# A change to a kernel

A Trainium2 kernel in raw Bass. Each change is traced through the code before it is run; then its result is given, and at the end why.

## The inputs

From the reference program:

~~~python
D_MODEL = 1024
BATCH = 1
SEQ = 256
DEPTH = 2
SGU_CHUNK = 128
SGU_GROUPS = 4
SGU_WIDTH = 512
SGU_GROUP_W = SGU_WIDTH // SGU_GROUPS
SSM_WIDTH = 512
SSM_GROUP = 16
SSM_GROUPS = SSM_WIDTH // SSM_GROUP
SSM_STATE = 64
DT_MIN = 0.001
DT_MAX = 0.1
ATT_HEADS = 8
HEAD_DIM = 64
ATT_WIDTH = ATT_HEADS * HEAD_DIM
MOBA_BLOCK = 256
MOBA_TOPK = 3
Q_CHUNK = 128
N_BRANCH = 3
IN_COLS = 2 * SGU_WIDTH + SSM_WIDTH + 3 * ATT_WIDTH + N_BRANCH * D_MODEL
D_FF = -(-8 * D_MODEL // (3 * 256)) * 256
DN_ALPHA = (2 * DEPTH) ** 0.25
DN_BETA = (8 * DEPTH) ** -0.25
LN_EPS = 1e-5
NEG_INF = -1e30
DEPTH_2 = 1
CTX_LEN = 256
GRID_W = 64
H_M = 8
D_HM = 64
W_M = H_M * D_HM
H_R = 8
D_HR = 64
W_R = H_R * D_HR
MIX_W = W_M + W_R
W_LORA = 64
A_LORA = 64
G_LORA = 128
CONV_K = 3
CONV_CH = 2 * W_M + 3 * W_R
SECTION_WIDTHS = (W_M, W_M, W_R, W_R, W_R, W_M, W_M, 4 * H_M, W_LORA, W_LORA, A_LORA, G_LORA)
IN_COLS_2 = sum(SECTION_WIDTHS)
CHUNK = 64
N_GROUPS = 4
E_PER_GROUP = 8
def setup_inputs(seed=0):
    out = dict(first_inputs(seed))
    for name, value in second_inputs(seed + 1).items():
        if name != "x":
            out[name + "_2"] = value
    return out
def setup_inputs(seed=0):
    import zlib
    import numpy as np
    out = dict(_drawn_inputs(seed))
    spreads = {}
    factors = {'sgu_ln_g': 5.478,
     'sgu_ln_b': 7.02,
     'sgu_b': 4.491,
     'ssm_lambda_re': 64.0,
     'ssm_lambda_im': 28.896,
     'ssm_log_dt': 27.24,
     'ssm_b_re': 37.44,
     'ssm_b_im': 35.856,
     'ssm_c_re': 23.56,
     'ssm_c_im': 30.296,
     'glu_b': 25.149,
     'm_bias_i_2': 3.523,
     'm_norm_w_2': 3.095,
     'r_kk_2': 35.754,
     'r_ka_2': 3.331,
     'r_norm_w_2': 3.056,
     'r_norm_b_2': 14.485,
     'ln2_b_2': 2.823,
     'rt_g_b_2': 4.578,
     'rt_e_b_2': 12.711}
    for name, (base, spread) in spreads.items():
        noise = np.random.default_rng([zlib.crc32(name.encode()), seed]).standard_normal(out[name].shape)
        drawn = base * np.exp(spread * noise) if base else spread * noise
        out[name] = jnp.asarray(drawn.astype(out[name].dtype))
    for name, factor in factors.items():
        out[name] = (out[name] * factor).astype(out[name].dtype)
    return out
~~~

## The kernel

This version passes the check below. Parts that the changes do not touch are left out, as marked.

~~~python
import math
from contextlib import ExitStack
import numpy as np
import concourse.bass as bass
from concourse import mybir
ALU = mybir.AluOpType
ACT = mybir.ActivationFunctionType
AX_X = mybir.AxisListType.X
F32 = mybir.dt.float32
P = 128
D = 1024
DC = D // P
T = 256
TT = T // P
DEPTH = 2
BANK = 512
# ... lines 17 to 22 left out
D_FF = 2816
FC = D_FF // P
IN_COLS = 2 * W5 + W5 + 3 * W5 + 3 * D
DN_ALPHA = (2 * DEPTH) ** 0.25
# ... lines 27 to 32 left out
W_IN_ORDER = [1, 2, 0, 3, 4, 5] + list(range(6, 12))
FFN_COLS = 256
FFN_UNITS = D_FF // FFN_COLS
W2_ROWS = 4
DMAS = {"w13": 2, "pair_in": 2, "one_in": 2}
PAIR_SLOTS = 4
W2_UNITS = -(-FC // W2_ROWS)
# ... lines 40 to 45 left out
def layer_groups():
    keys = [("v", 0), ("xT", 2), ("xT", 3), ("v", 1), ("vec", 0)] + [("ssm", i) for i in range(2)]
# ... lines 48 to 50 left out
    for n, key in enumerate((("u", 1), ("q", 0), ("q", 1))):
# ... lines 52 to 69 left out
    keys += [("mo", 0, 0), ("mo", 0, 1), ("mo", 1, 0), ("mo", 1, 1)]
# ... lines 71 to 77 stand in the diff
              ("k", 1): ("w_in", 4), ("av", 1): ("w_in", 5), ("glu", 1): ("glu_w", 0), ("br", 0, 3): ("w_a", 0),
# ... lines 79 to 81 left out
    closes |= {("f3", 0): ("w13", 0)} | {("fp", c, 3): ("w13", c) for c in range(1, FFN_UNITS)}
    return closes | {("f2", TT - 1, 1): ("w2", W2_UNITS - 1)}
# ... lines 84 to 88 left out
class Tickets:
    def __init__(self, phases, pick, n, counted=lambda ph, key: 1):
        self.at, base = {}, [0] * n
        for ph in phases:
            per = [0] * n
# ... lines 94 to 104 left out
    def value(self, key, it, ago=0):
        b, first, per = self.at[key]
        assert ago == 0 or first > ago * per, key
        return b, it * per + (first - ago * per)
class Chain:
    def __init__(self, sem, base=0, it=0, per=0):
        self.sem, self.base, self.it, self.per, self.n = sem, base, it, per, 0
    def count(self):
        self.n += 1
        return self.it * self.per + (self.base + self.n)
# ... lines 115 to 117 left out
class Kit:
    def __init__(self, nc, ctx, phases, events):
        self.closes = {g: u for ph in phases for g, u in ph.closes.items()}
        self.banks = Tickets(phases, lambda ph: ph.groups, BANKS)
# ... lines 122 to 130 left out
        sem = lambda name: ctx.enter_context(nc.semaphore(name))
# ... lines 132 to 136 left out
        self.per = dict(events)
        self.sem = {name: sem(name) for name in events}
        self.psum = ctx.enter_context(nc.psum_tensor("psum", [P, BANKS, BANK], F32))
        self.slot = ctx.enter_context(nc.sbuf_tensor("ring", [P, SLOTS, SLOT], F32))
    def bank(self, key):
        return self.psum[:, self.banks.at[key][0], :]
    def full(self, key):
        return self.used_up(self.closes[key]) if key in self.closes else self.bank_filled[self.banks.at[key][0]]
    def full_count(self, key, it=0, ago=0):
        if key in self.closes:
            return self.ring.value(self.closes[key], it, ago)[1] + 1
        return self.fills.value(key, it, ago)[1]
    def empty(self, key):
        return self.bank_drained[self.banks.at[key][0]]
    def empty_count(self, key, it=0):
        return self.banks.value(key, it)[1]
    def drained_count(self, key, it=0, ago=0):
        return self.banks.value(key, it, ago)[1] + 1
    def used_up(self, key):
        return self.slot_used[self.ring.at[key][0]]
    def free_count(self, key, it=0):
        return self.ring.value(key, it)[1]
    def landed(self, key):
        return self.slot_landed[self.ring.at[key][0]]
    def landed_count(self, key, it=0):
        _, first, per = self.landings.at[key]
        return it * (per * 16) + first * 16
    def weights(self, key, k, n):
        return self.slot[:, self.ring.at[key][0], 0:k * n].rearrange("p (k n) -> p k n", k=k)
    def slot_like(self, key, src):
        return self.weights(key, src.shape[1], src.shape[2])
    def count(self, name, it=0, n=None):
        unit = 16 if name.startswith("dma_") else 1
        n = self.per[name] if n is None else n
        return it * (self.per[name] * unit) + n * unit
LAYER_EVENTS = dict(
    dma_first=1, params_free=1, dma_params=24, dma_vrows=5, dma_ln=4, x_in=4, dt_row=1, ssm_dt=1, ssm_angle=1, ssm_trig=1, ssm_bbar=1,
# ... lines 174 to 181 stand in the diff
def layer_sync(sp, K, A):
    with sp.Fori(0, DEPTH) as l:
# ... lines 184 to 188 left out
        def load_in(c):
            sp.wait_ge(K.used_up(("w_in", c)), K.free_count(("w_in", c), l))
# ... lines 191 to 249 left out
def layer_tensor(pe, K):
# ... lines 251 to 255 left out
        bank = cols(P, 4)(K.bank(key))
# ... lines 257 to 265 left out
    for l in range(DEPTH):
# ... lines 267 to 284 left out
        def tokens(name, unit, tiles=range(TT)):
            first = unit == W_IN_ORDER[0] and 0 in tiles
# ... lines 287 to 310 left out
        bank = K.bank(("vec", 0))
# ... lines 312 to 317 left out
        bank = K.bank(("wT", 0))
# ... lines 319 to 459 left out
        for tt in range(TT):
            for hf in range(2):
                pe.wait_ge(K.landed(("w_out", hf)), K.landed_count(("w_out", hf), l))
# ... lines 463 to 472 left out
        def up(c, tokens=slice(0, T), first=True, last=True):
            both = K.weights(("w13", c), 2 * DC, FFN_COLS)
            for i, name in enumerate(("f1", "f3")):
# ... lines 476 to 478 left out
                for j in range(2):
                    for kc in range(DC):
                        ins = pe.matmul(bank[:, j, tokens], both[:, i * DC + kc, j * P:(j + 1) * P], K.xT[:, kc, tokens],
                                        start=kc == 0, stop=kc == DC - 1)
                if last:
                    ins.then_inc(K.full((name, c)), 1)
        def up_by_seven(c):
            both, sums = K.weights(("w13", c), 2 * DC, FFN_COLS), K.w13_sums[:, c % 2]
            b = lambda w, i, j: quarter(both, w, i, j)
            s1, s2, s3, s4 = (K.x_sums[:, i] for i in range(4))
            a11, a12, a22 = K.xT[:, 0:4, 0:P], K.xT[:, 4:8, 0:P], K.xT[:, 4:8, P:T]
            t2, t3, t4 = (lambda w, i=i: sums[:, i, w] for i in range(3))
            t1 = lambda w: b(w, 0, 1)
# ... lines 492 to 498 stand in the diff
                bank = K.bank(key).rearrange("p (x w n) -> p x w n", x=2, w=2)
                for x, (weights, moving) in enumerate(parts):
# ... lines 501 to 504 left out
        for tt in range(TT):
            if tt == 1:
                turn_tile("x1", "x1T", tt)
            if tt == 0:
                pe.wait_ge(K.landed(("w13", 0)), K.landed_count(("w13", 0), l))
            turned("x1T", tt)
            up(0, slice(tt * P, (tt + 1) * P), first=tt == 0, last=tt == 1)
# ... lines 512 to 538 stand in the diff
            pe.transpose(K.bank(("next", 0))[:, 0:P], K.vrows2, ident).then_inc(K.full(("next", 0)), 1)
            bank = K.bank(("next", 1))
            pe.transpose(bank[:, 0:P], K.crows[:, 0, :], ident)
            n = 9 * CONV_CHUNKS - P
            pe.transpose(bank[:, P:P + n], K.crows[0:n, 1, :], ident[0:n, 0:n]).then_inc(K.full(("next", 1)), 1)
# ... lines 544 to 549 stand in the diff
                pe.wait_ge(K.sem["x_in"], K.count("x_in", l, 2 * TT + i + 1))
                pe.wait_ge(K.empty(("next", i)), K.empty_count(("next", i), l))
                turn(("next", i), 0, i)
        for hf in range(2):
            down(W2_UNITS - 1, [(1, hf)])
        for i in range(2):
            pe.wait_ge(K.empty(("next", i)), K.drained_count(("next", i), l))
def layer_scalar(act, K):
    def turned_half(key, it, tt, i):
        act.wait_ge(K.full(key), K.full_count(key, it))
        bank = K.bank(key).rearrange("p (k n) -> p k n", k=4)
# ... lines 561 to 563 left out
    for l in range(DEPTH):
        def drain(key, dst, fn=ACT.Copy, src=lambda bank: bank, **kw):
            act.wait_ge(K.full(key), K.full_count(key, l))
            act.activation(dst, src(K.bank(key)), fn, **kw).then_inc(K.empty(key), 1)
# ... lines 568 to 571 left out
        drain(("v", 0), K.v_ln[:, 0, :], ACT.Gelu_apprx_tanh)
        turned_x("xT", 1)
        drain(("v", 1), K.v_ln[:, 1, :], ACT.Gelu_apprx_tanh)
# ... lines 575 to 580 left out
        for i in range(2):
            drain(("ssm", i), K.zssm[:, 2 * i:2 * i + 2, :], src=pairs)
        drain(("wT", 0), K.wT, src=lambda bank: bank.rearrange("p (g t) -> p g t", g=WC))
# ... lines 584 to 595 left out
        K.link_act = Chain(K.act_done, 0, l, ACT_LINKS)
# ... lines 597 to 610 left out
        for tt in range(TT):
# ... lines 612 to 617 left out
        for n in range(HEADS):
# ... lines 619 to 626 left out
            for g in GATES_WITH[n]:
                drain(("gate", g), K.gates[:, 2 * g:2 * g + 2, :], ACT.Sigmoid, src=pairs)
# ... lines 629 to 648 left out
        for tt in range(TT):
# ... lines 650 to 652 left out
        drain(("f1", 0), K.silu, ACT.Silu)
        for c in range(1, FFN_UNITS):
            if c >= 2:
                act.wait_ge(K.empty(("fp", c - 1, 1)), K.drained_count(("fp", c - 1, 1), l))
            act.wait_ge(K.full(("fp", c, 0)), K.full_count(("fp", c, 0), l))
            act.activation(K.p1, K.bank(("fp", c, 0))[:, 0:2 * P], ACT.Copy).then_inc(K.sem["p1_copied"], 1)
            act.wait_ge(K.sem["quarters"], K.count("quarters", l, c))
# ... lines 660 to 665 stand in the diff
            act.activation(K.x_std[:, tt:tt + 1], K.x_mv[:, tt, 1:2], ACT.Sqrt).then_inc(K.sem["x2_std"], 1)
            if tt == 0 and l < DEPTH - 1:
                for i in range(2):
                    turned_half(("next", i), l, 0, i)
            if tt == 0 and l == DEPTH - 1:
                second_std(act, K, 1)
def layer_gpsimd(pool, K):
    for l in range(DEPTH):
        link = Chain(K.pool_done, 0, l, POOL_LINKS)
# ... lines 675 to 679 left out
        def angles(n):
# ... lines 681 to 691 left out
            pool.tensor_tensor(angle, angle, K.pool_tmp[:, 0, :], ALU.subtract).then_inc(K.sem["angle"], 1)
# ... lines 693 to 714 left out
        for tt in range(TT):
# ... lines 716 to 724 left out
def layer_vector(dve, K):
    for l in range(DEPTH):
        link = Chain(K.dve_done, 0, l, 0)
        link.per = K.dve_links
        V, sv = K.vec, K.sv
        tt_op, ts_op = dve.tensor_tensor, dve.tensor_scalar
# ... lines 731 to 806 left out
        for tt in range(TT):
# ... lines 808 to 844 left out
        for tt in range(TT):
# ... lines 846 to 912 left out
        def second_norm(n):
            parts = [(K.nrm[:, 1, tt, :], 0, tt) for tt in range(TT)] if n == 0 else [(K.x_tok[:, n - 1, :], 1, n - 1)]
# ... lines 915 to 922 left out
            for x, s, tt in parts:
                ins = ts_op(K.nrm[:, 1 - s, tt, :], x, K.nrm_mv[:, s, tt, 0:1], K.nrm_std[:, s, tt:tt + 1], ALU.subtract, ALU.mult)
            ins.then_inc(K.sem["nrm"], 1)
        def norm(name, key, row, done):
            for tt in range(TT):
                x = K.x_tok[:, tt, :]
# ... lines 929 to 936 stand in the diff
                dve.wait_ge(K.sem["dma_ln"], K.count("dma_ln", l))
                dve.scalar_tensor_tensor(out=x, in0=x, scalar=K.x_mv[:, tt, 0:1], in1=K.ln_rows[:, row, :],
                                         op0=ALU.subtract, op1=ALU.mult).then_inc(link.sem, 1)
# ... lines 940 to 943 left out
                for hf in range(2):
                    part = slice(hf * BANK, (hf + 1) * BANK)
                    dve.scalar_tensor_tensor(out=x[:, part], in0=x[:, part], scalar=K.x_std[:, tt:tt + 1],
                                             in1=K.ln_rows[:, row + 1, part], op0=ALU.mult, op1=ALU.add).then_inc(K.sem[done], 1)
                if l == DEPTH - 1 and name == "x2":
                    dve.wait_ge(K.sem[done], K.count(done, l, 2 * TT + 2 * tt + 2))
                    second_norm(1 + tt)
        def weight_sums(c):
            dve.wait_ge(K.landed(("w13", c)), K.landed_count(("w13", c), l))
            both, sums = K.weights(("w13", c), 2 * DC, FFN_COLS), K.w13_sums[:, c % 2]
            b11, b12, b21, b22 = (quarter(both, slice(0, 2), i, j) for i in range(2) for j in range(2))
            t2, t3, t4 = (sums[:, i] for i in range(3))
            tt_op(t3, b22, b12, ALU.subtract).then_inc(link.sem, 1)
            dve.wait_ge(link.sem, link.count())
            tt_op(b12, b12, b11, ALU.subtract).then_inc(link.sem, 1)
# ... lines 959 to 965 stand in the diff
            a11, a12, a21, a22 = (K.xT[:, 4 * k:4 * k + 4, tt * P:(tt + 1) * P] for tt in range(TT) for k in range(2))
            s1, s2, s3, s4 = (K.x_sums[:, i] for i in range(4))
            tt_op(s1, a21, a22, ALU.add).then_inc(link.sem, 1)
            dve.wait_ge(link.sem, link.count())
# ... lines 970 to 976 stand in the diff
            out = K.quarters[:, n].rearrange("p w (m n) -> p m w n", m=4)
            u, v, u2 = (K.partial[:, :, i, :] for i in range(3))
            p1 = K.p1.rearrange("p (w n) -> p w n", w=2)
            if c == 1:
                dve.wait_ge(K.empty(("f3", 0)), K.drained_count(("f3", 0), l))
            elif c > 2:
                dve.wait_ge(K.sem["hidden_up"], K.count("hidden_up", l, c - 2))
            dve.wait_ge(K.sem["p1_copied"], K.count("p1_copied", l, c))
            dve.wait_ge(K.full(("fp", c, 1)), K.full_count(("fp", c, 1), l))
            tt_op(K.partial_and_first[n], banks[1], p1.unsqueeze(1).broadcast_to([P, 2, 2, P]), ALU.add).then_inc(K.empty(("fp", c, 1)), 1)
            dve.wait_ge(K.empty(("fp", c, 1)), K.drained_count(("fp", c, 1), l))
            tt_op(v, u, banks[0][:, 1], ALU.add).then_inc(K.empty(("fp", c, 0)), 1)
            dve.wait_ge(K.empty(("fp", c, 0)), K.drained_count(("fp", c, 0), l))
            dve.wait_ge(K.full(("fp", c, 2)), K.full_count(("fp", c, 2), l))
            tt_op(out[:, 2:4], v.unsqueeze(1).broadcast_to([P, 2, 2, P]), banks[2], ALU.add)
            tt_op(u2, u, banks[2][:, 1], ALU.add).then_inc(K.empty(("fp", c, 2)), 1)
            dve.wait_ge(K.empty(("fp", c, 2)), K.drained_count(("fp", c, 2), l))
            dve.wait_ge(K.full(("fp", c, 3)), K.full_count(("fp", c, 3), l))
# ... lines 995 to 1000 stand in the diff
        weight_sums(2)
        dve.wait_ge(K.empty(("f1", 0)), K.drained_count(("f1", 0), l))
        dve.wait_ge(K.full(("f3", 0)), K.full_count(("f3", 0), l))
        tt_op(K.hT[:, 0:2, :], pairs(K.silu), pairs(K.bank(("f3", 0))), ALU.mult).then_inc(K.empty(("f3", 0)), 1)
        for c in range(1, FFN_UNITS):
# ... lines 1006 to 1020 stand in the diff
HH = 8
ZS = 2
Z0 = 32
CH = 64
# ... lines 1025 to 1029 left out
EXPERTS, GROUPS_E, PER_GROUP, D_EXPERT = 32, 4, 8, 512
# ... lines 1031 to 1039 left out
STRIPS = 4
# ... lines 1041 to 1044 left out
    keys = [None] * (len(layer_groups()) % BANKS)
# ... lines 1046 to 1065 left out
LEVELS = 6
CHUNKS = S_ALL // CH
LAT = T // CH
JOINED = range(2, LEVELS - 1)
def wkv_groups():
    keys = [("vt", i) for i in range(CHUNKS // 2)]
# ... lines 1072 to 1101 left out
    keys = [(k, hp) for k in ("ym", "yv") for hp in range(HP)]
# ... lines 1103 to 1107 left out
PLACES = 64
# ... lines 1109 to 1116 left out
    keys = [("xg1", 0), ("first", 0), ("first", 1), ("in1", 0), ("putT1", 0), ("hidT1", 0), ("down1", 0)]
# ... lines 1118 to 1121 left out
    keys = [("in", 0), ("in", 1), ("hidT", 0), ("putT", 0), ("down", 0), ("hidT", 1), ("xg", 0), ("down", 1), ("xg", 1)]
# ... lines 1123 to 1167 left out
    for c, landed in enumerate(("dma_ada_0", "dma_ada_1")):
        weights = rows(A["w_ada_2"])[:, :, c * BANK:(c + 1) * BANK]
# ... lines 1170 to 1192 left out
def mid_tensor(pe, K):
    ident = K.ident
    def product(out, pairs_, last=None):
# ... lines 1196 to 1200 left out
    def strips(c, key, unit):
# ... lines 1202 to 1209 left out
        bank = K.bank(key)
        per = DC // STRIPS
# ... lines 1212 to 1231 left out
        bank = K.bank(("hT", s, q)).rearrange("p (k n) -> p k n", k=2)
# ... lines 1233 to 1240 left out
    for tt in range(TT):
# ... lines 1242 to 1257 left out
    bank = K.bank(("lw", 0))
    product(bank, [(w[:, kc, 32:160], K.hsT[:, kc, :]) for kc in range(DC)], ("lw", 0))
    pe.wait_ge(K.empty(("la", 0)), K.empty_count(("la", 0)))
    bank = K.bank(("la", 0))
    product(bank[0:64, :], [(w[:, kc, 160:224], K.hsT[:, kc, :]) for kc in range(DC)], ("la", 0))
    pe.wait_ge(K.empty(("lg", 0)), K.empty_count(("lg", 0)))
    bank = K.bank(("lg", 0))
# ... lines 1265 to 1287 left out
        bank = K.bank(("al", c))
# ... lines 1289 to 1298 left out
        bank = K.bank(("gl", i))
# ... lines 1300 to 1317 left out
        bank = K.bank(("mv", i))
# ... lines 1319 to 1323 left out
        bank = K.bank(("bs", i))
# ... lines 1325 to 1330 left out
        row, key = ("late_row", i), ("late_col", i)
# ... lines 1332 to 1336 left out
    bank = K.bank(("gT", 0))
    n = Z0 + HH
    for i in range(SB):
        ins = pe.transpose(bank[:, i * n:(i + 1) * n], K.g_row[0:n, i * P:(i + 1) * P], ident[0:n, 0:n])
# ... lines 1341 to 1365 left out
        bank = K.bank(("em", hp))
# ... lines 1367 to 1400 left out
        bank = K.bank((mean, hp))
# ... lines 1402 to 1405 left out
        bank = K.bank((var, hp))
# ... lines 1407 to 1412 left out
def second_std(act, K, n):
    act.wait_ge(K.sem["nrm_var"], K.count("nrm_var", 0, n + 1))
    std, var = ((K.nrm_std[:, 0, :], K.nrm_mv[:, 0, :, 1]) if n == 0 else
                (K.nrm_std[:, 1, n - 1:n], K.nrm_mv[:, 1, n - 1:n, 1]))
    act.activation(std, var, ACT.Sqrt).then_inc(K.sem["nrm_std"], 1)
def mid_open_scalar(act, K, l):
    for i, (dst, n) in enumerate(((K.vec2, P), (K.taps.rearrange("p t c -> p (t c)"), 9 * CONV_CHUNKS))):
# ... lines 1420 to 1426 left out
    act.wait_ge(K.link_act.sem, K.link_act.count())
# ... lines 1428 to 1434 stand in the diff
        act.wait_ge(K.full(key), K.full_count(key))
        act.activation(dst, src(K.bank(key)[parts, 0:n]), fn, **kw).then_inc(K.empty(key), 1)
    col = lambda name, i=0, n=1: K.vec2[:, VROWS[name][0] + i:VROWS[name][0] + i + n]
    for i in range(4):
        drain(("mod_row", i), K.hsT[:, i, :])
        if i == 2:
            second_std(act, K, 2)
    act.wait_ge(K.sem["mod"], K.count("mod", 0, 1))
    for s in range(2):
        for q in (0, 2):
            act.wait_ge(K.full(("hT", s, q)), K.full_count(("hT", s, q)))
            bank = K.bank(("hT", s, q))
# ... lines 1447 to 1450 left out
            ins.then_inc(K.empty(("hT", s, q)), 1)
# ... lines 1452 to 1458 left out
        ins = act.activation(K.row_t[r, :], K.row_t[r, :], ACT.Ln, bias=1.0)
    ins.then_inc(K.sem["gate_ln"], 1)
    drain(("lw", 0), K.lwT, ACT.Tanh)
    drain(("la", 0), K.laT[0:64, :], parts=slice(0, 64))
    drain(("lg", 0), K.lgT, ACT.Sigmoid, n=T)
    def centre(name, i, base, dst, n):
        act.wait_ge(K.full((name, i)), K.full_count((name, i)))
        bank = K.bank((name, i))
# ... lines 1467 to 1514 left out
    for hp in range(HP):
# ... lines 1516 to 1531 left out
        drain(("em", hp), K.guard, ACT.Exp)
        late_row(hp)
        drain(("den", hp), K.den_abs, ACT.Abs)
# ... lines 1535 to 1543 left out
def head_norm_scalar(act, K, var, squared, centred, eps, used):
# ... lines 1545 to 1549 left out
    for hp in range(HP):
        if hp >= 2:
            act.wait_ge(K.sem[used], K.count(used, 0, hp - 1))
        act.wait_ge(K.full((var, hp)), K.full_count((var, hp)))
# ... lines 1554 to 1561 stand in the diff
    pool.memset(K.head_ones, 0.0).then_inc(link.sem, 1)
# ... lines 1563 to 1572 left out
        at = 0 if z == 0 else CH - 1
        pool.memset(view[:, :, at:at + 1], 0.0).then_inc(link.sem, 1)
        pool.wait_ge(link.sem, link.count())
    pool.wait_ge(K.sem["x_in"], K.count("x_in", DEPTH))
# ... lines 1577 to 1596 left out
    K.pool_base = link.base + link.n
def modulation(dve, K, link, m, sums):
    at = VROWS["b_ada"][0] + 24 * m
# ... lines 1600 to 1603 left out
def mid_vector(dve, K):
    link = Chain(K.dve_done, K.dve_base)
    tt_op, ts_op, stt = dve.tensor_tensor, dve.tensor_scalar, dve.scalar_tensor_tensor
# ... lines 1607 to 1630 left out
    bank = K.bank(("lif", 0))
# ... lines 1632 to 1634 left out
        ins = ts_op(K.lf_row[r, :], bank[f, :], K.bias_f[f, :], None, ALU.add)
# ... lines 1636 to 1659 left out
        ins = tt_op(K.neg_m[r, :], K.neg_G[r, :], b[r, T:], ALU.subtract)
# ... lines 1661 to 1665 left out
    def conv(name, key, dst, c, base, lat_only):
        dve.wait_ge(K.full(key), K.full_count(key))
        bank = K.bank(key)
# ... lines 1669 to 1672 left out
        last = None
        for dy, dx in conv_taps():
            w = K.taps[:, 3 * (dy + 1) + dx + 1, base + c:base + c + 1]
            for ctx in ((False,) if lat_only or dy else (False, True)):
# ... lines 1677 to 1685 left out
                last = stt(out=o, in0=i, scalar=w, in1=o, op0=ALU.mult, op1=ALU.add)
# ... lines 1687 to 1710 left out
    for c in range(4):
        last = conv("rr", ("rr", c // 2), K.r_T, c, 8, True)
# ... lines 1713 to 1724 left out
    for c in range(4):
        last = conv("mk", ("mk", c), K.km, c, 4, False)
# ... lines 1727 to 1743 left out
    for c in range(4):
        last = conv("mq", ("mq", c // 2), K.qm, c, 0, True)
# ... lines 1746 to 1756 left out
        bank = K.bank(("bs", i)).rearrange("p (k n) -> p k n", k=2)
# ... lines 1758 to 1762 left out
    for hp in range(HP):
        for z in range(ZS):
            for hh in range(2):
                h = 2 * hp + hh
                dve.wait_ge(K.sem["masked"], K.count("masked", 0, turn_m(hp, z, hh)))
                for i in range(2):
                    dve.wait_ge(K.full(("qk", h, i)), K.full_count(("qk", h, i)))
                    bank = K.bank(("qk", h, i)).rearrange("p (k n) -> p k n", k=2)
                    part = K.st[:, hh, z, 2 * i:2 * i + 2, :]
# ... lines 1772 to 1795 left out
        ins = tt_op(K.mixed[:, hp, :], K.mixed[:, hp, :], K.mixed_gate[:, hp, :], ALU.mult)
# ... lines 1797 to 1801 left out
    K.dve_base = link.base + link.n
# ... lines 1803 to 1816 left out
def chunk_at(c, z):
    first = (c // LAT) * T
# ... lines 1819 to 1825 left out
def by_pair(bank, n=P):
    return bank[:, 0:HP * n].rearrange("p (u n) -> p u n", u=HP)
def by_two(bank, n=2):
# ... lines 1829 to 1833 left out
        at = chunk_at(c, z)
# ... lines 1835 to 1837 left out
        bank = by_pair(K.bank(key), n * CH)
# ... lines 1839 to 1844 left out
        for key in keys:
# ... lines 1846 to 1851 left out
        key = ("m", c, z)
        pe.wait_ge(K.empty(key), K.empty_count(key))
        bank = by_two(K.bank(key))
# ... lines 1855 to 1860 left out
        t, key = K.wkv[z], ("t1", c, z)
        pe.wait_ge(K.empty(key), K.empty_count(key))
        bank = by_two(K.bank(key))
# ... lines 1864 to 1869 left out
        key = ("vt", i)
        pe.wait_ge(K.empty(key), K.empty_count(key))
        bank = by_two(K.bank(key))
# ... lines 1873 to 1974 left out
def wkv_scalar(act, K):
# ... lines 1976 to 1981 left out
        at = chunk_at(c, z)
# ... lines 1983 to 1994 left out
    for c in range(CHUNKS):
# ... lines 1996 to 2009 left out
        for n in range(1, LEVELS):
            for z in range(ZS):
# ... lines 2012 to 2015 left out
                last = slice(1 if n == LEVELS - 1 else 0, 2)
# ... lines 2017 to 2026 left out
def wkv_vector(dve, K):
    tt_op, stt = dve.tensor_tensor, dve.scalar_tensor_tensor
    spread = lambda a: a.unsqueeze(1).broadcast_to([P, HP, *a.shape[1:]])
    def hats(c, z):
        t, at = K.wkv[z], chunk_at(c, z)
        dve.wait_ge(K.sem["decay"], turn_of(c, z))
        p = t.p[:, c % 2]
        before, upto = (p[:, :, 0:CH], p[:, :, 1:CH + 1]) if z == 0 else (p[:, :, 1:CH + 1], p[:, :, 0:CH])
# ... lines 2035 to 2042 left out
        key = ("mr", c, z)
        dve.wait_ge(K.full(key), K.full_count(key))
        ins = tt_op(t.strict_out(c, lat), by_two(K.bank(key))[:, :, 0:n, :], spread(K.masks[:, z, 0:n, :]), ALU.mult)
# ... lines 2046 to 2057 left out
        key = ("nr", c, z)
        dve.wait_ge(K.full(key), K.full_count(key))
        ins = tt_op(t.pairs_out(c, lat), by_two(K.bank(key))[:, :, 0:n, :], spread(K.masks[:, z, 0:n, :]), ALU.mult)
        ins.then_inc(K.empty(key) if lat else K.sem["pairs"], 1)
    def moved(c, z):
        t, key = K.wkv[z], ("gr", c, z)
# ... lines 2064 to 2071 left out
    def outputs(c, z):
# ... lines 2073 to 2083 left out
        if c < CHUNKS - 1:
            key = ("st", c, z)
            last = t.p[:, c % 2, :, CH:CH + 1] if z == 0 else t.p[:, c % 2, :, 0:1]
            dve.wait_ge(K.full(key), K.full_count(key))
            tt_op(t.s, by_pair(K.bank(key), CH), last.broadcast_to([P, HP, CH]), ALU.mult).then_inc(K.empty(key), 1)
    def grow(n, c, z):
        t, key, last = K.wkv[z], grown_by(n, c, z), grown_by(n - 1, c, z)
# ... lines 2091 to 2122 left out
    link = Chain(K.pool_done, K.pool_base)
# ... lines 2124 to 2143 left out
    pool.iota(K.rank, pattern=[[-1, EXPERTS]], base=EXPERTS, channel_multiplier=0, allow_small_or_imprecise_dtypes=True).then_inc(link.sem, 1)
# ... lines 2145 to 2156 left out
    K.pool_base = link.base + link.n
    pool.sem_inc(K.sem["wkv_tiles"], 1)
def tail_sync(sp, K, A):
# ... lines 2160 to 2162 left out
    def weights(kind, c):
        src = A["w_out_2"]
        sp.wait_ge(K.used_up((kind, c)), K.free_count((kind, c)))
        part = rows(src)[:, :, c * BANK:(c + 1) * BANK]
        sp.dma_start(K.slot_like((kind, c), part), part).then_inc(K.landed((kind, c)), 16)
# ... lines 2168 to 2181 left out
    for unit, sources in (("in", (A["ex_gate_2"], A["ex_up_2"])), ("down", (A["ex_down_2"],))):
        for a, dst in zip(sources, K.pair_w["pair_" + unit, 1]):
            k = a.shape[2] // P
            part = a[0, bass.ds(e, 1)].rearrange("a (p k) n -> p (a k) n", k=k)
            sp.dma_start(dst.rearrange("p (k n) -> p k n", k=k), part).then_inc(K.landed(("one_" + unit, 0)), 16)
def tail_tensor(pe, K):
    def gate_rows(i):
        pe.wait_ge(K.sem["diag"], K.count("diag", 0, i + 1))
        for hf in range(2):
# ... lines 2191 to 2198 left out
        bank = K.bank(("out2", tt, hf))
        for kc in kcs:
# ... lines 2201 to 2214 left out
        bank = K.bank(("rt", tt))
        out = bank[:, 0:GROUPS_E + EXPERTS]
        pe.matmul(out, K.ones[0:1, :], K.rt_bias[0:1, :], start=True, stop=False)
        for kc in range(DC):
# ... lines 2219 to 2223 left out
    for hf in range(2):
        pe.wait_ge(K.landed(("wo2", hf)), K.landed_count(("wo2", hf)))
    for tt in range(TT):
        for hf in range(2):
# ... lines 2228 to 2230 left out
    for tt in range(TT):
        for hf in range(2):
            out_product(tt, hf, range(DC // 2, DC)).then_inc(K.full(("out2", tt, hf)), 1)
    pe.wait_ge(K.sem["dma_rt"], K.count("dma_rt"))
    for tt in range(TT):
# ... lines 2236 to 2239 left out
    for key in (("pos", 0), ("pos", 1), ("total", 0)):
# ... lines 2241 to 2244 left out
    first = K.bank(("pos", 0))[:, EXPERTS:2 * EXPERTS]
# ... lines 2246 to 2251 left out
    for tt in range(TT):
        for hf in range(2):
# ... lines 2254 to 2265 left out
        for hf in range(2):
# ... lines 2267 to 2272 left out
    for tt in range(TT):
# ... lines 2274 to 2288 left out
    for tt in range(TT):
# ... lines 2290 to 2292 left out
    for tt in range(TT):
        for hf in range(2):
# ... lines 2295 to 2317 left out
def tail_vector(dve, K):
    link = Chain(K.dve_done, K.dve_base)
    tt_op, ts_op, stt = dve.tensor_tensor, dve.tensor_scalar, dve.scalar_tensor_tensor
# ... lines 2321 to 2325 left out
    sums = flat(K.late_raw)
# ... lines 2327 to 2344 left out
    for tt in range(TT):
        for hf in range(2):
            part = slice(hf * BANK, (hf + 1) * BANK)
# ... lines 2348 to 2363 left out
    for tt in range(TT):
        route(dve, K, link, tt)
    plan(dve, K, link)
    K.dve_base = link.base + link.n
def route(dve, K, link, tt):
    tt_op, ts_op, stt = dve.tensor_tensor, dve.tensor_scalar, dve.scalar_tensor_tensor
    dve.wait_ge(K.full(("rt", tt)), K.full_count(("rt", tt)))
    bank = K.bank(("rt", tt))
# ... lines 2372 to 2412 left out
    tt_op, ts_op = dve.tensor_tensor, dve.tensor_scalar
# ... lines 2414 to 2423 left out
def plan(dve, K, link):
# ... lines 2425 to 2428 left out
    blocks, ends, first, apart = (K.plan[:, k, :] for k in range(4))
# ... lines 2430 to 2672 left out
def gated_output(dve, K, j, hf, bank):
    part = slice(hf * PLACES, (hf + 1) * PLACES)
    return dve.tensor_tensor(K.p_out[j * PLACES:(j + 1) * PLACES, hf, :], bank[part, :],
                             K.g_rows[part, 1, hf * BANK:(hf + 1) * BANK], ALU.mult)
def pair_vector(dve, K):
# ... lines 2678 to 2704 left out
    for hf in range(2):
        for tt in range(TT):
            key = ("put1", tt, hf)
            part = slice(hf * BANK, (hf + 1) * BANK)
# ... lines 2709 to 2715 left out
    with dve.Fori(0, PAIRS) as i, dve.If(i * 2 < blocks):
# ... lines 2717 to 2740 left out
        for hf in range(2):
            for tt in range(TT):
                key = ("put", tt, hf)
                part = K.acc[:, tt, hf * BANK:(hf + 1) * BANK]
# ... lines 2745 to 2779 left out
def layer_tiles(K, tile):
# ... lines 2781 to 2790 left out
    assert K.early.shape[1] * SLOT <= 6 * WC * T + DC * T
    K.hT = tile(FC, T)
# ... lines 2793 to 2795 left out
    K.bT_re, K.bT_im = tile(BANK), tile(BANK)
# ... lines 2797 to 2802 stand in the diff
    K.sv, K.decay = tile(11, ST), tile(ST)
    K.v_mv, K.v_std, K.x_mv, K.x_std, K.bn = tile(TT, 2), tile(TT), tile(TT, 2), tile(TT), tile(2, 6)
    at = tile.at
    K.p1 = tile(2 * P)
# ... lines 2807 to 2811 left out
    K.quarters = tile.sbuf[:, tile.at:tile.at + 4 * BANK].rearrange("p (i w n) -> p i w n", i=2, w=2)
# ... lines 2813 to 2815 left out
    K.dve_tmp = tile(4, BANK)
    K.silu = K.dve_tmp[:, 2, :]
    at = tile.at
    K.ln_rows = tile(4, D)
# ... lines 2820 to 2823 left out
    K.bbar_re, K.bbar_im = (h.rearrange("p a b -> p (a b)")[:, 0:ST * 32].rearrange("p (a b) -> p a b", a=ST)
# ... lines 2825 to 2831 stand in the diff
        self.nk = tile(HP * 3, CH).rearrange("p (u n) t -> p u n t", u=HP)
# ... lines 2833 to 2939 left out
def constants(pool, K):
# ... lines 2941 to 2955 left out
    for lo, n, base in ((0, P, 0), (P, T, -P)):
        part = K.distance[:, lo:lo + n]
        pool.iota(part, pattern=[[1, n]], base=base, channel_multiplier=-1, allow_small_or_imprecise_dtypes=True).then_inc(link.sem, 1)
        pool.wait_ge(link.sem, link.count())
        pool.affine_select(out=part, in_=part, compare_op=ALU.is_ge, fill=MASKED, base=-base,
# ... lines 2961 to 2963 left out
    for n in range(STRIPS):
# ... lines 2965 to 2971 stand in the diff
              Phase("mid", 1, mid_groups(), mid_units(), mid_closes()),
              Phase("wkv", 1, wkv_groups(), [], {}),
              Phase("tail", 1, tail_groups(), tail_units(), tail_closes()),
              Phase("first", 1, first_groups(), first_units(), first_closes()),
              Phase("pairs", PAIRS, pair_groups(), pair_units(), pair_closes())]
    with ExitStack() as ctx:
        sem = lambda name: ctx.enter_context(nc.semaphore(name))
        K = Kit(nc, ctx, phases, LAYER_EVENTS | MID_EVENTS | CHUNK_EVENTS | TAIL_EVENTS | ONE_EVENTS | PAIR_EVENTS)
# ... lines 2980 to 2982 left out
        K.dve_links = DVE_LINKS
        K.dve_base, K.act_base, K.pool_base = DEPTH * DVE_LINKS, DEPTH * ACT_LINKS, DEPTH * POOL_LINKS
# ... lines 2985 to 2994 left out
        def _(sp):
            for tt, landed in enumerate((K.dma_x, K.dma_x_2)):
                sp.dma_start(K.x_tok[:, tt, :], A["x"][0, tt * P:(tt + 1) * P, :]).then_inc(landed, 16)
# ... lines 2998 to 3001 left out
            for tt in range(TT):
                sp.wait_ge(K.sem["x5"], K.count("x5", 0, tt + 1))
                sp.dma_start(out[0, tt * P:(tt + 1) * P, :], K.x_tok[:, tt, :]).then_inc(K.dma_out, 16)
# ... lines 3005 to 3053 left out
~~~

## The check

Each version is built for the chip and then run in the instruction-level simulator with its race detector on. The run must end, and the outputs must be finite and agree with the reference within bounds. A version can fail by a data race, a semaphore race, a deadlock, NaN or inf, wrong values, a read of memory that it has not written, or a refusal by the build. The simulator fills memory that was never written with NaN and refuses most reads of bytes that still belong to an earlier tile.

## Change 1, to the kernel above

~~~diff
--- before.py
+++ after.py
@@ -71,7 +71,7 @@
     keys += [("x1T", 0), ("x1T", 1), ("f1", 0), ("f3", 0), ("x1T", 2), ("x1T", 3)]
     for c in range(1, FFN_UNITS):
         keys += [("fp", c, i) for i in range(4)]
-    keys += [("f2", tt, hf) for tt in range(TT) for hf in range(2)]
+    keys += [("p", 1), ("f2", 0, 0), ("f2", 0, 1), ("p", 6), ("p", 5), ("p", 7), ("f2", 1, 0), ("f2", 1, 1)]
     return keys + [("next", i) for i in range(2)]
 def layer_closes():
     closes = {("ssm", 1): ("w_in", 2), ("v", 1): ("w_in", 1), ("u", 1): ("w_in", 0), ("q", 1): ("w_in", 3),
@@ -174,8 +174,18 @@
     angle=8, cos_sin=8, scanned=8, h_ready=8, y_gelu=4, glu_out=1,
     v_var=1, v_std=1, v_norm=1, v_ready=1, tril=1,
     neg_max=8, exped=8, probs=8, merged=4, x1_var=2, x1_std=2, x1=4, x2_var=2, x2_std=2,
-    up_sums=FFN_UNITS, p1_copied=FFN_UNITS - 1, quarters=FFN_UNITS - 1, silued=FFN_UNITS - 1, hidden_up=FFN_UNITS - 1,
+    sums=19, p1_copied=FFN_UNITS - 1, quarters=FFN_UNITS - 1, silued=FFN_UNITS - 1, hidden_up=FFN_UNITS - 1,
 )
+BY_SEVEN = 4
+def sums_order():
+    order = [("w13", 1), ("x", 0), ("w13", 2)]
+    for c in range(1, FFN_UNITS):
+        order += [("w13", c + 2)] if c + 2 < FFN_UNITS else [("w2", 0)] if c == FFN_UNITS - 2 else []
+        order += [("h", c - 6)] if c in (6, 7) else []
+    return order + [("w2", 1), ("h", 2), ("w2", 2), ("h", 3), ("w2", 3)]
+def turn_of_sums(key):
+    return sums_order().index(key) + 1
+assert len(sums_order()) == LAYER_EVENTS["sums"]
 def quarter(both, w, a, b):
     both = both.rearrange("p (w k) n -> p w k n", w=2)
     return both[:, w, 4 * a:4 * a + 4, b * P:(b + 1) * P]
@@ -492,7 +502,7 @@
             banks = [[(lambda w: b(w, 0, 0), a11), (t1, s1)], [(t2, s2), (lambda w: b(w, 1, 0), a12)],
                      [(lambda w: b(w, 1, 1), s4), (t3, s3)], [(t4, a22)]]
             pe.wait_ge(K.landed(("w13", c)), K.landed_count(("w13", c), l))
-            pe.wait_ge(K.sem["up_sums"], K.count("up_sums", l, c + 1))
+            pe.wait_ge(K.sem["sums"], K.count("sums", l, max(turn_of_sums(("w13", c)), turn_of_sums(("x", 0)))))
             for i, parts in enumerate(banks):
                 key = ("fp", c, i)
                 pe.wait_ge(K.empty(key), K.empty_count(key, l))
@@ -512,27 +522,56 @@
         for c in range(1, FFN_UNITS):
             up_by_seven(c)
         banks = {(tt, hf): K.bank(("f2", tt, hf)) for tt in range(TT) for hf in range(2)}
-        for key in banks:
-            pe.wait_ge(K.empty(("f2", *key)), K.empty_count(("f2", *key), l))
+        def hidden_ready(kc):
+            if kc == 0:
+                pe.wait_ge(K.empty(("f3", 0)), K.drained_count(("f3", 0), l))
+            elif kc % 2 == 0:
+                pe.wait_ge(K.sem["hidden_up"], K.count("hidden_up", l, kc // 2))
+        def down_by_seven(u):
+            pe.wait_ge(K.landed(("w2", u)), K.landed_count(("w2", u), l))
+            w, sums = K.weights(("w2", u), W2_ROWS, D), K.w2_sums[:, (u + 1) % 2]
+            b = lambda i, j: w[:, 2 * i:2 * i + 2, j * BANK:(j + 1) * BANK]
+            h = lambda i, tt: K.hT[:, 4 * u + 2 * i:4 * u + 2 * i + 2, tt * P:(tt + 1) * P]
+            s1, s2, s4 = (K.h_sums[:, u % 2, i] for i in range(3))
+            products = [(("p", 1), h(0, 0), b(0, 0)), (("f2", 0, 0), h(1, 0), b(1, 0)), (("f2", 0, 1), s4, b(1, 1)),
+                        (("p", 6), s2, sums[:, 0]), (("p", 5), s1, b(0, 1)), (("p", 7), h(0, 1), sums[:, 1]),
+                        (("f2", 1, 0), h(1, 1), sums[:, 2])]
+            for n, (key, tokens, weights) in enumerate(products):
+                if n == 0:
+                    hidden_ready(4 * u)
+                elif n == 1:
+                    hidden_ready(4 * u + 2)
+                elif n == 2:
+                    pe.wait_ge(K.sem["sums"], K.count("sums", l, turn_of_sums(("h", u))))
+                elif n == 3:
+                    pe.wait_ge(K.sem["sums"], K.count("sums", l, turn_of_sums(("w2", u))))
+                if u == 0:
+                    pe.wait_ge(K.empty(key), K.empty_count(key, l))
+                for k in range(2):
+                    ins = pe.matmul(K.bank(key), tokens[:, k, :], weights[:, k, :], start=u == k == 0,
+                                    stop=key[0] == "p" and u == BY_SEVEN - 1 and k == 1)
+                if key[0] == "p" and u == BY_SEVEN - 1:
+                    ins.then_inc(K.full(key), 1)
+            ins.then_inc(K.used_up(("w2", u)), 1)
         def down(u, keys):
             n = min(W2_ROWS, FC - u * W2_ROWS)
             w = K.weights(("w2", u), n, D)
             for i in range(n):
                 kc = u * W2_ROWS + i
-                if kc == 0:
-                    pe.wait_ge(K.empty(("f3", 0)), K.drained_count(("f3", 0), l))
-                elif kc % 2 == 0:
-                    pe.wait_ge(K.sem["hidden_up"], K.count("hidden_up", l, kc // 2))
+                hidden_ready(kc)
                 for tt, hf in keys:
+                    first = (tt, hf) == (1, 1) and kc == BY_SEVEN * W2_ROWS
+                    if first:
+                        pe.wait_ge(K.empty(("f2", 1, 1)), K.empty_count(("f2", 1, 1), l))
                     ins = pe.matmul(banks[tt, hf], K.hT[:, kc, tt * P:(tt + 1) * P], w[:, i, hf * BANK:(hf + 1) * BANK],
-                                    start=kc == 0, stop=kc == FC - 1)
+                                    start=first, stop=kc == FC - 1)
                     if kc == FC - 1:
                         ins.then_inc(K.full(("f2", tt, hf)), 1)
             return ins
-        for u in range(W2_UNITS - 2):
-            pe.wait_ge(K.landed(("w2", u)), K.landed_count(("w2", u), l))
-            down(u, list(banks)).then_inc(K.used_up(("w2", u)), 1)
-        if l == DEPTH - 1:
+        assert BY_SEVEN == W2_UNITS - 2
+        for u in range(BY_SEVEN):
+            down_by_seven(u)
+        def next_turned():
             pe.wait_ge(K.sem["dma_vec"], K.count("dma_vec"))
             for i in range(2):
                 pe.wait_ge(K.empty(("next", i)), K.empty_count(("next", i), l))
@@ -544,6 +583,8 @@
         for u in range(W2_UNITS - 2, W2_UNITS):
             pe.wait_ge(K.landed(("w2", u)), K.landed_count(("w2", u), l))
             down(u, [(0, hf) for hf in range(2)])
+            if l == DEPTH - 1 and u == W2_UNITS - 2:
+                next_turned()
         down(W2_UNITS - 2, [(1, hf) for hf in range(2)]).then_inc(K.used_up(("w2", W2_UNITS - 2)), 1)
         if l < DEPTH - 1:
             for i in range(2):
@@ -660,6 +701,9 @@
             gate = K.quarters[:, c % 2, 0, :]
             act.activation(gate, gate, ACT.Silu).then_inc(K.sem["silued"], 1)
         if l == DEPTH - 1:
+            second_std(act, K, 0)
+        drain(("p", 1), K.dve_tmp[:, 0, :])
+        if l == DEPTH - 1:
             mid_open_scalar(act, K, l)
         for tt in range(TT):
             act.wait_ge(K.sem["x2_var"], K.count("x2_var", l, tt + 1))
@@ -929,8 +973,11 @@
                 for hf in range(2):
                     part = K.x_tok[:, tt, hf * BANK:(hf + 1) * BANK]
                     dve.wait_ge(K.full((key, tt, hf)), K.full_count((key, tt, hf), l))
-                    dve.scalar_tensor_tensor(out=part, in0=part, scalar=DN_ALPHA, in1=K.bank((key, tt, hf)),
-                                                       op0=ALU.mult, op1=ALU.add).then_inc(K.empty((key, tt, hf)), 1)
+                    if key == "f2":
+                        tt_op(part, part, K.bank((key, tt, hf)), ALU.add).then_inc(K.empty((key, tt, hf)), 1)
+                    else:
+                        dve.scalar_tensor_tensor(out=part, in0=part, scalar=DN_ALPHA, in1=K.bank((key, tt, hf)),
+                                                 op0=ALU.mult, op1=ALU.add).then_inc(K.empty((key, tt, hf)), 1)
                     dve.wait_ge(K.empty((key, tt, hf)), K.drained_count((key, tt, hf), l))
                 stats(x, K.x_mv[:, tt, :], K.bn, 2)
                 ts_op(K.x_mv[:, tt, 1:2], K.x_mv[:, tt, 1:2], LN_EPS, None, ALU.add).then_inc(K.sem[name + "_var"], 1)
@@ -959,7 +1006,7 @@
             dve.wait_ge(link.sem, link.count())
             tt_op(t2, b22, b12, ALU.subtract).then_inc(link.sem, 1)
             dve.wait_ge(link.sem, link.count())
-            tt_op(t4, b21, t2, ALU.subtract).then_inc(K.sem["up_sums"], 1)
+            tt_op(t4, b21, t2, ALU.subtract).then_inc(K.sem["sums"], 1)
         def token_sums():
             for q in range(4):
                 dve.wait_ge(K.empty(("x1T", q)), K.drained_count(("x1T", q), l))
@@ -970,7 +1017,7 @@
             tt_op(s2, s1, a11, ALU.subtract).then_inc(link.sem, 1)
             dve.wait_ge(link.sem, link.count())
             tt_op(s4, a12, s2, ALU.subtract)
-            tt_op(s3, a11, a21, ALU.subtract).then_inc(K.sem["up_sums"], 1)
+            tt_op(s3, a11, a21, ALU.subtract).then_inc(K.sem["sums"], 1)
         def blocks(c):
             n = c % 2
             banks = [K.bank(("fp", c, i)).rearrange("p (x w n) -> p x w n", x=2, w=2) for i in range(4)]
@@ -995,6 +1042,55 @@
             tt_op(out[:, 1], u2, banks[3][:, 0], ALU.add).then_inc(K.empty(("fp", c, 3)), 1)
             dve.wait_ge(K.empty(("fp", c, 3)), K.drained_count(("fp", c, 3), l))
             dve.sem_inc(K.sem["quarters"], 1)
+        def down_weight_sums(u):
+            dve.wait_ge(K.landed(("w2", u)), K.landed_count(("w2", u), l))
+            if u >= 2:
+                dve.wait_ge(K.used_up(("w2", u - 2)), K.free_count(("w2", u - 2), l) + 1)
+            w, sums = K.weights(("w2", u), W2_ROWS, D), K.w2_sums[:, (u + 1) % 2]
+            b11, b12, b21, b22 = (w[:, 2 * i:2 * i + 2, j * BANK:(j + 1) * BANK] for i in range(2) for j in range(2))
+            t2, t3, t4 = (sums[:, i] for i in range(3))
+            tt_op(t3, b22, b12, ALU.subtract).then_inc(link.sem, 1)
+            dve.wait_ge(link.sem, link.count())
+            tt_op(b12, b12, b11, ALU.subtract).then_inc(link.sem, 1)
+            dve.wait_ge(link.sem, link.count())
+            tt_op(t2, b22, b12, ALU.subtract).then_inc(link.sem, 1)
+            dve.wait_ge(link.sem, link.count())
+            tt_op(t4, b21, t2, ALU.subtract).then_inc(K.sem["sums"], 1)
+        def hidden_sums(u):
+            dve.wait_ge(K.sem["hidden_up"], K.count("hidden_up", l, 2 * u + 1))
+            if u == 0:
+                dve.wait_ge(K.empty(("f3", 0)), K.drained_count(("f3", 0), l))
+            if u >= 2:
+                dve.wait_ge(K.used_up(("w2", u - 2)), K.free_count(("w2", u - 2), l) + 1)
+            a11, a12, a21, a22 = (K.hT[:, 4 * u + 2 * i:4 * u + 2 * i + 2, tt * P:(tt + 1) * P] for tt in range(TT) for i in range(2))
+            s1, s2, s4 = (K.h_sums[:, u % 2, i] for i in range(3))
+            tt_op(s1, a21, a22, ALU.add).then_inc(link.sem, 1)
+            dve.wait_ge(link.sem, link.count())
+            tt_op(s2, s1, a11, ALU.subtract).then_inc(link.sem, 1)
+            dve.wait_ge(link.sem, link.count())
+            tt_op(s4, a12, s2, ALU.subtract)
+            tt_op(a21, a11, a21, ALU.subtract).then_inc(K.sem["sums"], 1)
+        def residual():
+            x = lambda tt, hf: K.x_tok[:, tt, hf * BANK:(hf + 1) * BANK]
+            scaled = lambda out, add: dve.scalar_tensor_tensor(out=out, in0=out, scalar=DN_ALPHA, in1=add, op0=ALU.mult, op1=ALU.add)
+            p1, u, v = (K.dve_tmp[:, i, :] for i in range(3))
+            dve.wait_ge(K.empty(("p", 1)), K.drained_count(("p", 1), l))
+            scaled(x(0, 0), p1)
+            dve.wait_ge(K.full(("p", 6)), K.full_count(("p", 6), l))
+            tt_op(u, p1, K.bank(("p", 6)), ALU.add).then_inc(K.empty(("p", 6)), 1)
+            dve.wait_ge(K.empty(("p", 6)), K.drained_count(("p", 6), l))
+            dve.wait_ge(K.full(("p", 5)), K.full_count(("p", 5), l))
+            tt_op(v, u, K.bank(("p", 5)), ALU.add).then_inc(K.empty(("p", 5)), 1)
+            scaled(x(1, 0), u).then_inc(link.sem, 1)
+            dve.wait_ge(K.empty(("p", 5)), K.drained_count(("p", 5), l))
+            scaled(x(0, 1), v)
+            scaled(x(1, 1), v).then_inc(link.sem, 1)
+            link.count()
+            dve.wait_ge(link.sem, link.count())
+            dve.wait_ge(K.full(("p", 7)), K.full_count(("p", 7), l))
+            tt_op(x(1, 0), x(1, 0), K.bank(("p", 7)), ALU.add)
+            tt_op(x(1, 1), x(1, 1), K.bank(("p", 7)), ALU.add).then_inc(K.empty(("p", 7)), 1)
+            dve.wait_ge(K.empty(("p", 7)), K.drained_count(("p", 7), l))
         norm("x1", "mo", 0, "x1")
         weight_sums(1)
         token_sums()
@@ -1006,15 +1102,25 @@
             blocks(c)
             if c + 2 < FFN_UNITS:
                 weight_sums(c + 2)
+            elif c == FFN_UNITS - 2:
+                down_weight_sums(0)
             dve.wait_ge(K.sem["silued"], K.count("silued", l, c))
             tt_op(K.hT[:, 2 * c:2 * c + 2, :], pairs(K.quarters[:, c % 2, 0, :]), pairs(K.quarters[:, c % 2, 1, :]), ALU.mult).then_inc(
                 K.sem["hidden_up"], 1)
+            if c in (6, 7):
+                hidden_sums(c - 6)
+        down_weight_sums(1)
+        hidden_sums(2)
+        down_weight_sums(2)
         if l == DEPTH - 1:
             dve.wait_ge(K.sem["hidden_up"], K.count("hidden_up", l))
             dve.wait_ge(K.sem["dma_ctx"], K.count("dma_ctx"))
             second_norm(0)
+        hidden_sums(3)
+        down_weight_sums(3)
+        residual()
         norm("x2", "f2", 2, "x_in")
-        assert l == DEPTH - 1 or link.n == link.per
+        assert l == DEPTH - 1 or link.n == link.per, link.n
     K.dve_base = (DEPTH - 1) * link.per + link.n
 S_ALL = 2 * T
 SB = S_ALL // P
@@ -1428,7 +1534,6 @@
     act.activation(K.c_strip.rearrange("p k (r n) -> p k r n", n=2), K.c_col.unsqueeze(2).broadcast_to([P, DC, STRIP // 2, 2]),
                    ACT.Copy).then_inc(K.sem["silu_c"], 1)
     K.act_base = l * ACT_LINKS + K.link_act.n
-    second_std(act, K, 0)
 def mid_scalar(act, K):
     link = Chain(K.act_done, K.act_base)
     def drain(key, dst, fn=ACT.Copy, n=BANK, parts=slice(None), src=lambda b: b, **kw):
@@ -1554,8 +1659,7 @@
         act.activation(K.hn_v[:, hp % 2, :], K.bank((var, hp))[:, 0:T], ACT.Sqrt, bias=eps).then_inc(K.empty((var, hp)), 1)
 def mid_gpsimd(pool, K):
     link = Chain(K.pool_done, K.pool_base)
-    last = ("fp", FFN_UNITS - 1, 3)
-    pool.wait_ge(K.full(last), K.full_count(last, DEPTH - 1))
+    pool.wait_ge(K.used_up(("w2", BY_SEVEN - 1)), K.free_count(("w2", BY_SEVEN - 1), DEPTH - 1) + 1)
     for tile in (K.neg_G, K.neg_m, K.gate_w):
         pool.memset(tile, 0.0).then_inc(link.sem, 1)
         pool.wait_ge(link.sem, link.count())
@@ -2797,6 +2901,9 @@
     K.cT_re, K.cT_im = tile(WC, P), tile(WC, P)
     K.b_nat_re, K.b_nat_im = tile(ST, 32), tile(ST, 32)
     K.c_nat_re, K.c_nat_im = tile(WC, P), tile(WC, P)
+    at, tile.at = tile.at, tile.at + 290
+    K.h_sums = tile(2, 3, 2 * P).rearrange("p i s (k n) -> p i s k n", k=2)
+    tile.at = at
     K.w_nat, K.wT = tile(WC, P), tile(WC, P)
     K.vrows, K.vec, K.dtrow, K.sgu_bias = tile(P), tile(P), tile(2), tile(W5)
     K.v_gain, K.v_bias = (K.oT.rearrange("p a b -> p (a b)")[:, i * W5:(i + 1) * W5] for i in range(2))
@@ -2825,7 +2932,9 @@
                             for h in (K.h_re, K.h_im))
     K.angle, K.pool_tmp = tile(2, BANK), tile(2, BANK)
     tile.at -= 2 * 3 * 2 * BANK
-    K.w13_sums = tile(2, 3, 8 * P).rearrange("p i t (w k n) -> p i t w k n", w=2, k=4)
+    sums = tile(2, 3, 2 * BANK)
+    K.w13_sums = sums.rearrange("p i t (w k n) -> p i t w k n", w=2, k=4)
+    K.w2_sums = sums.rearrange("p i t (k n) -> p i t k n", k=2)
 class Wkv:
     def __init__(self, tile):
         self.x = tile(HP * 16, CH).rearrange("p (u n) t -> p u n t", u=HP)
@@ -2965,7 +3074,7 @@
         pool.tensor_tensor(K.sel, K.sel, K.ident[:, STRIP * n:STRIP * n + 2], ALU.add).then_inc(link.sem, 1)
         pool.wait_ge(link.sem, link.count())
     pool.memset(K.vrows2, 0.0).then_inc(K.sem["rows_clear"], 1)
-DVE_LINKS, ACT_LINKS, POOL_LINKS = 150, 8, 67
+DVE_LINKS, ACT_LINKS, POOL_LINKS = 172, 8, 67
 def program(nc, A, out):
     phases = [Phase("open", 1, [("open", i) for i in range(2)], [], {}),
               Phase("layers", DEPTH, layer_groups(), layer_units(), layer_closes()),
~~~

### Trace

1. The diff, in order.
 - `layer_groups`: four f2 keys become eight, `p1, f2(0,0), f2(0,1), p6, p5, p7, f2(1,0), f2(1,1)`, still followed by `next 0, next 1`.
 - Events: `up_sums` becomes `sums=19`, with `sums_order`/`turn_of_sums`. `up_by_seven` waits on it.
 - PE: `hidden_ready`, `down_by_seven` for units 0..3, ordinary `down` for units 4 and 5, and `next_turned()` moved inside the tail loop.
 - ACT: `second_std(0)` moved, and a drain of p1 into `dve_tmp[0]` added.
 - DVE: the f2 add loses its alpha; `down_weight_sums`, `hidden_sums` and `residual` are new.
 - GpSimd: the first wait of mid moves to `used_up` of w2 unit 3.
 - Tiles: `h_sums` overlaid at +290; `w2_sums` is a view of the `w13_sums` bytes. DVE_LINKS goes from 150 to 172.

2. Algebra. Is the seven-product form right? s1=a21+a22, s2=s1-a11, s4=a12-s2, s3=a11-a21 (in place of a21); t1=b12-b11 (in place of b12), t3=b22-b12, t2=b22-t1, t4=b21-t2. Products: p1=a11·b11, f2(0,0)=a12·b21, f2(0,1)=s4·b22, p6=s2·t2, p5=s1·t1, p7=s3·t3, f2(1,0)=a22·t4. `residual` adds p1 to (0,0); p1+p6+p5 to (0,1); p1+p6+p7 to (1,0); p1+p6+p5+p7 to (1,1). With t4 negated these are Winograd's four outputs. Alpha is applied once per half, in `scaled`; the later f2 addition has none. Values agree.

3. Counts. FFN_UNITS=11. `sums_order` has 3 entries, then w13 3..10 (8), w2 0 (1), h0 and h1 (2), then 5: 19. DVE issues w13 8 and then h0 at c=6, w13 9 and then h1 at c=7, w2 0 at c=9: the same order. After the loop it issues w2 1, h2, w2 2, h3, w2 3, also the same. Links: 4·3 + 4·2 + 2 = 22, and 150+22 = 172. This closes.

4. Does DVE overwrite operands under PE? b12 is rewritten by `down_weight_sums(u)`. PE reads b11, b21 and b22 in products 0..2, and waits for turn ("w2", u) at n == 3, before b(0,1) in product 4. a21 is rewritten before turn ("h", u), which PE awaits at n == 2, before h(0,1) in product 5. The double buffers are protected by `used_up(("w2", u - 2))`, whose increment sits on the last matmul of that unit; the Trainium skill's TensorE page states that matmuls complete in program order. Hidden readiness: u=0 needs f3 and hidden_up 1; u=3 needs 7, which covers chunks 14 and 15. Ordered.

5. Accumulation flags. `start=u == k == 0` is true only at u=0, k=0, once for each of the seven banks. p banks stop at u=3, k=1 and increment full there. f2(1,1) starts at kc=16 inside the late `down(4, [(1,...)])`, after its empty wait. f2(0,0), f2(0,1) and f2(1,0) continue through units 4 and 5 and increment full only at kc=21. Each group has its own bank, so no start clears another group's bits.

6. Overlay of `h_sums`. It is 2·3·256=1536 floats from 290 to 1826. `w_nat`, `wT`, `vrows`, `vec`, `dtrow` and `sgu_bias` begin at 0. With WC=4 (512 // 128) the first two take 1024, so `vrows` and `vec` lie inside. The last uses of these in the layer and the waits of the next layer's loads are left out. The question stays open on the printed lines.

7. ACT's new drain. p1 full comes after `down_by_seven(3)`, which waits for w2 3's sums, the last DVE sums. ACT writes `dve_tmp[0]`; DVE's `residual` waits for `drained_count` of p1 before reading it. `second_std(0)` waits for `nrm_var`, raised by `second_norm(0)`, which DVE reaches before `hidden_sums(3)` and which stands directly behind waits for hidden_up and a DMA. PE can reach unit 2 meanwhile. No cycle at this point.

8. Banks for `next`. `psum` is [P, BANKS, 512] in fp32, and the PSUM page of the Trainium skill gives 8 banks of 512 fp32 per partition, so BANKS is at most 8. The body of `Tickets` is partly left out, but the mid phase pads with `[None] * (len(layer_groups()) % BANKS)`, which has meaning for position modulo BANKS. Call p1's bank b. The eight new keys fill b..b+7. `next 0` then gets b (p1's) and `next 1` gets b+1, the bank of f2(0,0). Before the change only four keys lay between, and `next` followed fp(10,0) and fp(10,1), drained early.

9. Run PE in layer 0. `down(4, tt 0)`, `down(5, tt 0)`, `down(4, tt 1)`, then the `next` turns wait for empty. f2(0,0) is full by then, and DVE's `norm("x2", ...)` drains it. Layer 0 passes this point.

10. Run PE in layer 1. The loop is `for u in range(4, 6)`. At u=4: `down(4, [(0,0),(0,1)])` does kc 16..19, with no full increment. Then `if l == DEPTH - 1 and u == W2_UNITS - 2: next_turned()` is true at u=4. Inside, `for i in range(2): pe.wait_ge(K.empty(("next", i)), K.empty_count(("next", i), l))`. For i=0 the p1 bank is drained by ACT. For i=1 the count includes the drain of f2(0,0).

11. Who performs that drain? Only DVE in `norm("x2", "f2", ...)`, after `K.full(("f2", 0, 0))`. That increment is attached at kc == FC-1 = 21, in `down(5, ...)`, which PE issues after `next_turned()` returns. PE waits for DVE; DVE waits for a matmul queued behind PE's own wait. Could an earlier drain supply the number? `drained_count` is the ticket value plus one, so the successor's empty count needs exactly its predecessor's drain. ACT cannot break the cycle: it has gone on to `mid_open_scalar`, where it waits for `next` to be full, and never touches f2.

12. Weighing. The algebra, counts and operand ordering close. The overlay is only an open possibility. The circular wait in layer 1 holds on every schedule, given round-robin bank assignment. The forecast is that the run stops in the second layer with PE at the wait for empty `("next", 1)`, DVE waiting for f2(0,0) to fill and ACT waiting for `next 0`.

Verdict before the run: it deadlocks (chance of passing: 6 in 100).

### Result

The version deadlocked.

~~~text
DeadlockException: Deadlock detected!
simulate(): machine quiescent with 15 timeline(s) still parked — deadlock:
  Core 0: ACT waits for PE, PE waits for ACT.
  The program has branches, so an instruction said to be still to come may never run.
  Core 0: ACT is stuck at I-1695 (Activation, kernel.py:1527): bank4_filled (Sem104) is 33 and must be >= 34. PE I-5933 (Matmult, kernel.py:578) would add 1, but PE is stuck at it; 55 more instructions would add to it.
  Core 0: PE is stuck at I-5933 (Matmult, kernel.py:578): bank5_drained (Sem113) is 37 and must be >= 38. ACT I-1697 (Activation, kernel.py:1527) would add 1, but comes 1 instruction after I-1695, where ACT is stuck; 58 more instructions would add to
~~~

## Trying a fix

Steps 10 and 11 found this: PE waits for `bank5_drained` 38, the drain of `("f2", 0, 0)`, and ACT for `bank4_filled` 34, `("next", 0)`. The message's end is cut. The predecessor of `("next", 1)` must finish before the tail; placing `("p", 6)` there keeps `next_turned()` early.

~~~diff
--- before.py
+++ after.py
@@ -72,5 +72,5 @@
     for c in range(1, FFN_UNITS):
         keys += [("fp", c, i) for i in range(4)]
-    keys += [("p", 1), ("f2", 0, 0), ("f2", 0, 1), ("p", 6), ("p", 5), ("p", 7), ("f2", 1, 0), ("f2", 1, 1)]
+    keys += [("p", 1), ("p", 6), ("f2", 0, 0), ("f2", 0, 1), ("p", 5), ("p", 7), ("f2", 1, 0), ("f2", 1, 1)]
     return keys + [("next", i) for i in range(2)]
 def layer_closes():
~~~

Both `next` banks now follow p groups, filled in `down_by_seven(3)` and drained by ACT and by `residual` without any tail matmul. Eight keys remain, so the later banks and each bank's number of fills and drains stay the same. All eight groups still have separate banks. The remaining risk is a fault that the deadlock hid, above all in left-out tile overlays such as that of `h_sums`, or in the mid phase. It leaves the outcome favourable, not certain. Chance of passing: 84 in 100.

The patched version passed the check.

The run confirms that the new key order removes the circular wait and that nothing behind it failed the check; the patched version was not run on a chip. The patch cures the fault with a changed bank assignment and adds no wait. It gives up no part of the change: the seven products and the early `next_turned()` stay. PE still waits there, now for `residual()` to drain p6.

## Why change 1 failed

The deciding rule comes from the code: a bank's new key waits for its previous key's drain, so that drain must not depend on anything PE issues after the wait. Before the change `next` followed `("fp", 10, 0)` and `("fp", 10, 1)`, both drained in `blocks(10)`, which no tail matmul feeds.

A chip would hang too (not run): the cycle is made of the kernel's semaphore waits, and the debugging page of the Trainium skill lists unsatisfiable waits as a hang cause.

The trace in hindsight. The forecast was right, and by the real cause. Steps 8 to 11 decided it.

Step 7 is false in "p1 full comes after `down_by_seven(3)`, which waits for w2 3's sums": p1's increment is product n == 0 of unit 3, before the n == 3 wait; the latest sums it needs are turn 17, `("w2", 2)`, not 19. Step 4 does not hold for every unit in "The double buffers are protected by `used_up(("w2", u - 2))`": the line stands under `if u >= 2`, so it covers units 2 and 3. For units 0 and 1 the halves of `w2_sums` last held the sums of w13 units 9 and 10, and DVE has waited for the products that read them in `blocks(9)` and `blocks(10)`.

Step 6 rested on left-out lines; the patched version keeps that overlay, so it raised nothing in the simulator. Step 8's round robin was inferred, and both runs agree with it.

To carry over. When keys are added or reordered in a rotating bank list, find which earlier key each later one inherits its bank from, and check that the drain does not depend, directly or through another engine, on anything that the waiting engine has still to issue after the wait; here that was the matmul that fills the earlier group.
